# A change to a kernel

A Trainium2 kernel in raw Bass. Each change is traced through the code before it is run; then its result is given, and at the end why.

## The inputs

From the reference program:

~~~python
D_MODEL = 1024
BATCH = 1
SEQ = 512
DEPTH = 2
DEC_BATCH = 1
DEC_SEQ = 64
PAST_LEN = 1024
CHUNK = 64
N_PREV_CHUNKS = 8
N_BAND = N_PREV_CHUNKS + 1
BAND_ROWS = N_PREV_CHUNKS * CHUNK
D_MIX = D_MODEL
HEADS_A = 8
HEAD_DIM_A = 64
WIDTH_A = HEADS_A * HEAD_DIM_A
HEADS_R = 4
HEAD_DIM_R = 128
WIDTH_R = HEADS_R * HEAD_DIM_R
N_PROJ = 3 * WIDTH_A + 4 * WIDTH_R
REL_CLIP = 2 * CHUNK
D_FF = -(-8 * D_MODEL // (3 * 256)) * 256
ROPE_BASE = 10000.0
RMS_EPS = 1e-6
GN_EPS = 1e-5
NEG_INF = -1e30
kernel_name = "hybrid_band_attn_retention_stream_step"
_drawn_inputs = setup_inputs
def setup_inputs(seed: int = 0) -> dict:
    key = jax.random.key(seed)
    ks = jax.random.split(key, 16)
    a_rows = min(BAND_ROWS, PAST_LEN)
    nrm = lambda k, shape, s: jax.random.normal(k, shape, jnp.float32) * s
    return {
        "x_prompt": nrm(ks[0], (BATCH, SEQ, D_MODEL), 1.0),
        "x_sample": nrm(ks[1], (DEC_BATCH, DEC_SEQ, D_MODEL), 1.0),
        "cache_a_k": nrm(ks[2], (DEPTH, DEC_BATCH, a_rows, HEADS_A, HEAD_DIM_A), 1.0),
        "cache_a_v": nrm(ks[3], (DEPTH, DEC_BATCH, a_rows, HEADS_A, HEAD_DIM_A), 1.0),
        "state_ret": nrm(ks[4], (DEPTH, DEC_BATCH, HEADS_R, HEAD_DIM_R, HEAD_DIM_R), 0.5),
        "norm_mix": 1.0 + nrm(ks[5], (DEPTH, D_MODEL), 0.02),
        "w_in": nrm(ks[6], (DEPTH, D_MODEL, N_PROJ), D_MODEL ** -0.5),
        "q_norm": 1.0 + nrm(ks[7], (DEPTH, HEAD_DIM_A), 0.02),
        "k_norm": 1.0 + nrm(ks[8], (DEPTH, HEAD_DIM_A), 0.02),
        "rel_table": nrm(ks[9], (DEPTH, HEADS_A, 2 * REL_CLIP + 1), 0.1),
        "ret_norm": 1.0 + nrm(ks[10], (DEPTH, WIDTH_R), 0.02),
        "w_out": nrm(ks[11], (DEPTH, D_MIX, D_MODEL), D_MIX ** -0.5),
        "norm_ffn": 1.0 + nrm(ks[12], (DEPTH, D_MODEL), 0.02),
        "w_gate": nrm(ks[13], (DEPTH, D_MODEL, D_FF), D_MODEL ** -0.5),
        "w_up": nrm(ks[14], (DEPTH, D_MODEL, D_FF), D_MODEL ** -0.5),
        "w_down": nrm(ks[15], (DEPTH, D_FF, D_MODEL), D_FF ** -0.5),
    }
def setup_inputs(seed=0):
    import zlib
    import numpy as np
    out = dict(_drawn_inputs(seed))
    spreads = {}
    factors = {'q_norm': 8.0,
     'k_norm': 2.693,
     'rel_table': 4.834,
     'ret_norm': 4.476,
     'norm_ffn': 2.759,
     'cache_a_k': 8.0,
     'cache_a_v': 8.0}
    for name, (base, spread) in spreads.items():
        noise = np.random.default_rng([zlib.crc32(name.encode()), seed]).standard_normal(out[name].shape)
        drawn = base * np.exp(spread * noise) if base else spread * noise
        out[name] = __import__('jax').numpy.asarray(drawn.astype(out[name].dtype))
    for name, factor in factors.items():
        out[name] = (out[name] * factor).astype(out[name].dtype)
    return out
~~~

## The kernel

This version passes the check below. Parts that the changes do not touch are left out, as marked.

~~~python
import concourse.bass as bass
from concourse import mybir
from contextlib import ExitStack
F32 = mybir.dt.float32
F32R = mybir.dt.float32r
ALU = mybir.AluOpType
ACT = mybir.ActivationFunctionType
P = 128
DEPTH = 2
D = 1024
KD = D // P
SEQ, DEC = 512, 64
TOK = SEQ + DEC
HALF = TOK // 2
QT = SEQ // P
TT = QT + 1
HA, DA = 8, 64
HR, DR = 4, 128
WA, WR = HA * DA, HR * DR
# ... lines 20 to 23 left out
FT = DFF // P // GROUPS
U_IN = (3 * WA + 4 * WR) // P
U_OUT = D // P
U_LAYER = U_IN + U_OUT + GROUPS * U_OUT
KH = KD // 2
SEVEN = 7
G_PROD = SEVEN * FT
RING = 2
# ... lines 32 to 34 left out
EV = RING + KD
# ... lines 36 to 50 left out
def tok(t):
    return slice(t * P, t * P + rows(t))
# ... lines 53 to 60 left out
def build(nc, x_prompt, x_sample, cache_k, cache_v, state_in, norm_mix, w_in, q_norm, k_norm, rel_table,
# ... lines 62 to 64 left out
    with ctx:
        ROW = TOK * 4
        base = (nc.sbuf_base + 31) // 32 * 32
        A_X = base
        A_MIX = A_X + KD * ROW
        A_SH = A_MIX + 2 * KD * ROW
        A_W = A_SH + 2 * KD * ROW + 2 * FT * ROW
        UNIT = FT * P * 4
        A_ATT = A_W + 3 * RING * UNIT
# ... lines 74 to 76 left out
        def place(name, shape, dt, at):
            return nc.alloc_sbuf_tensor_at(name, shape, dt, offset=at)
        nc.alloc_sbuf_tensor("arena", [P, (A_MISC - base) // 4], F32)
        x = place("x", [P, KD, TOK], F32, A_X)
        mix = place("mix", [P, KD, 2, TOK], F32R, A_MIX)
        qk = place("qk", [P, 2 * WA // P, TOK], F32, A_SH)
# ... lines 83 to 87 left out
        vt = place("vt", [P, 4, TOK], F32, A_SH + 12 * ROW)
        qk_ret = place("qk_ret", [P, 8, TOK], F32, A_SH + 16 * ROW)
        A_T = A_SH + 24 * ROW
        va = place("va", [P, TT, WA], F32, A_T)
# ... lines 92 to 117 left out
        assert A_FIRST + 2 * KD * P * 4 <= A_ACT + 2 * FT * ROW
        mix_sq = qk_ret
        next_sq = place("next_sq", [P, KD, TOK], F32, A_SH)
        SLOT = KH * P * 4
        A_HI = A_W + 4 * SLOT
        A_LO = A_HI + 6 * SLOT
        A_RAW2 = A_MIX + 2 * KD * ROW - 4 * SLOT
        assert A_LO + 6 * SLOT <= A_ATT and 3 * KH * 2 * HROW <= 2 * KD * ROW - 4 * SLOT
# ... lines 126 to 131 stand in the diff
        lo_down = [place(f"lo_down{i}", [P, FT, P], F32R, A_LO + DOWN_AT * i) for i in range(RING)]
        pair_raw = [place(f"pair_raw{i}", [P, 2, 2, KH * P], F32, at) for i, at in enumerate((A_W, A_RAW2))]
        first_raw = place("first_raw", [P, 2, 2, KH * P], F32, A_FIRST)
        A_PAIR = A_ATT + 4 * SLOT
        FACTORS = ("S2", "S1", "A11", "A12", "S3", "S4")
        f_hi = {name: place(f"hi_{name}", [P, KH, P], F32R, A_HI + SLOT * i) for i, name in enumerate(FACTORS)}
        f_lo = {name: place(f"lo_{name}", [P, KH, P], F32R, A_LO + SLOT * i) for i, name in enumerate(FACTORS)}
        f_hi["A22"] = place("hi_A22", [P, KH, P], F32R, A_PAIR)
        f_lo["A22"] = place("lo_A22", [P, KH, P], F32R, A_PAIR + SLOT)
        w_sum = {name: place(f"sum_{name}", [P, KH * P], F32, at) for name, at in (
            ("S1", A_STRIP), ("S2", A_STRIP + SLOT), ("S3", A_PAIR + 2 * SLOT), ("S4", A_PAIR + 3 * SLOT))}
# ... lines 143 to 151 left out
        sc = place("sc", [P, RING, 2, SEQ], F32, A_ATT)
        pt = place("pt", [P, RING, 2, SEQ], F32, A_ATT + RING * 2 * SEQ * 4)
        work = place("work", [P, 3, TOK], F32, A_ATT)
        swap = place("swap", [P, TOK], F32, A_ATT + RING * 2 * SEQ * 4)
        p_ret = place("p_ret", [P, RING, TOK], F32, A_ATT)
        qd = place("qd", [P, RING, TOK - P], F32, A_ATT + RING * TOK * 4)
# ... lines 158 to 163 stand in the diff
        pt_c = place("pt_c", [P, 2, SEQ], F32, A_HI + 2 * SLOT)
        pt_dec = place("pt_dec", [P, SEQ], F32, A_PT + 4 * W_A * 4)
        pt_own = place("pt_own", [P, P], F32, A_LO + 2 * SLOT + 2 * W_A * 4)
        assert 4 * W_A + SEQ <= 2 * RING * SEQ and 2 * SEQ * 4 <= 2 * SLOT and (2 * W_A + P) * 4 <= 2 * SLOT
        sc_dec = sc.rearrange("p r a b -> p r (a b)")
        strip_odd = place("strip_odd", [P, 2, STRIP], F32, A_STRIP)
        strips = (strip_even, strip_odd)
        att = [place(f"att{p}", [P, 2, TOK], F32R, at) for p, at in enumerate((A_T, A_T + 2 * ROW, A_S2, A_STRIP))]
        assert 2 * 2 * ROW <= TT * WA * 4 and 2 * ROW <= RING * STRIP * 4
# ... lines 173 to 178 left out
        inv = sb("inv", [P, TT])
# ... lines 180 to 188 left out
        ps = ctx.enter_context(nc.psum_tensor("ps", [P, 8, 512], F32))
        def sem(name):
            return ctx.enter_context(nc.semaphore(name))
        raw_loaded = [sem(f"raw_loaded{s}") for s in range(RING)]
        hi_done, lo_done, w_used, evacuated = sem("hi_done"), sem("lo_done"), sem("w_used"), sem("evacuated")
# ... lines 194 to 199 left out
        h_hi, h_lo, sq_done, sq_sum = sem("h_hi"), sem("h_lo"), sem("sq_done"), sem("sq_sum")
        half_ps, half_out = sem("half_ps"), sem("half_out")
        rms_stat, rms_root, rms_inv, rms_bcast, rms_row = (sem(n) for n in (
# ... lines 203 to 205 left out
        qk_stat, qk_root, qk_inv, qk_hi, qk_lo, qk_bcast, qk_normed = (sem(n) for n in (
            "qk_stat", "qk_root", "qk_inv", "qk_hi", "qk_lo", "qk_bcast", "qk_normed"))
        ret_ready, tok_ps, tok_evac, g_silu = (sem(n) for n in ("ret_ready", "tok_ps", "tok_evac", "g_silu"))
# ... lines 209 to 216 left out
        qbd_zero, qbd_ready, spread_in_sb, spread_set = sem("qbd_zero"), sem("qbd_ready"), sem("spread_in_sb"), sem("spread_set")
# ... lines 218 to 233 left out
        passed = {e.engine: sem(f"passed_{i}") for i, e in enumerate((nc.gpsimd, nc.scalar, nc.vector, nc.tensor, nc.sync))}
        y_ps, y_out = sem("y_ps"), sem("y_out")
        y_copied = [sem(f"y_copied{i}") for i in range(2)]
        y_last = sem("y_last")
        att_moved = sem("att_moved")
        rows_set = sem("rows_set")
        last_ps, last_x, qk_gains_in = sem("last_ps"), sem("last_x"), sem("qk_gains_in")
# ... lines 241 to 246 stand in the diff
        cos, sin = cst[:, C_COS:C_COS + SEQ], cst[:, C_SIN:C_SIN + SEQ]
        def dense(s):
            return ps[:, 2 * s:2 * s + 2, 0:HALF]
        def halves(ap):
            return ap.rearrange("p (a b) -> p a b", a=2)
        def head_rows(h):
            return slice(DA * (h % 2), DA * (h % 2) + DA)
        def x_count(l, which):
            return U_LAYER * l + (RING if which == 0 else U_IN + EV)
        def wait_apart(eng, *waits):
            for semaphore, count in waits:
                eng.wait_ge(semaphore, count)
            eng.sem_inc(passed[eng.engine], 1)
# ... lines 260 to 265 stand in the diff
        OPERAND.update({name: (sums_b, i) for i, name in enumerate(("T2", "T3", "T4"))})
        FIRST_PAIRS = (("A11", "S1", "A12", "S2", "S4", "S3"), ("A11", "S1", "S2", "A12", "S4", "S3"))
        STEPS = ("A11", "A22", "S2", "S1", "A12", "S3", "S4")
        FACTOR_OF = {"A11": "B11", "A12": "B21", "A22": "T4", "S1": "T1", "S2": "T2", "S3": "T3", "S4": "B22"}
        class Pair:
            def __init__(self, i, off, g):
# ... lines 272 to 296 left out
        ITEMS_A = [(p, tiles) for p in range(PAIRS) for tiles in TILES_A]
        NA = len(ITEMS_A)
        STEPS_A = NA + 2
        FIRST_HALF = 3 * WA // P
# ... lines 301 to 304 left out
        assert FIRST_R == 2 * (UNITS_H - HR)
        NORM_ORDER = [j + 4 * i for j in range(4) for i in range(2)]
        def probs_home(p, tiles):
            return {0: pt_a[p % 2], 2: pt_b, 3: pt_c, QT: pt_dec}[tiles[0]]
        def ahead(k):
            return k % IA == 1 and IA < k < NA
        def opening(k):
            return ahead(k + 1)
        def score_bank(k):
            return 6 if ahead(k) else 2
        def keys_of(tiles):
# ... lines 316 to 322 stand in the diff
            return i % 2 if i < FIRST_R else 6 + i % 2
        def prompt_rows(ap, n):
            dims = [list(d) for d in ap.ap]
            return bass.AP(tensor=ap.tensor, offset=ap.offset, ap=[dims[0], [0, n]] + dims[1:])
        SPARE = HALF
        CUT = 3 * P
# ... lines 329 to 332 left out
        def ret_tok(t):
            return tok(t) if t < QT else LATE
        def tok_rows(group, t):
            return P if group == 2 else rows(t)
        @block.sync
        def _(sp):
            sp.dma_start(cst[:, C_ID:C_ID + P], const[:, C_ID:C_ID + P]).then_inc(ident_in, 16)
            def load(slot, n, src, dst, also=0):
                sp.wait_ge(hi_done, n + 1 + also)
                sp.wait_ge(lo_done, n + 1 + also)
                sp.dma_start(dst[slot][:], src).then_inc(raw_loaded[slot], 16)
            def load_in(l, c, s, also=0):
                load(s, U_LAYER * l + c + s,
                     w_in[l].rearrange("(k p) n -> p k n", p=P)[:, :, bass.ds((c + s) * P, P)], raw_of, also)
            for s in range(KD // 2):
                c = slice(2 * P * s, 2 * P * s + 2 * P)
                sp.dma_start(stage[:, 0:QT, c], x_prompt[0].rearrange("(t p) d -> p t d", p=P)[:, :, c]).then_inc(x_in[s], 16)
                if s == 0:
                    load_in(0, 0, 0, also=1)
                if s:
                    sp.dma_start(stage[0:DEC, QT, c], x_sample[0][:, c]).then_inc(x_rest_in[s - 1], 16)
            for l in range(DEPTH):
# ... lines 355 to 361 stand in the diff
                sp.wait_ge(tok_evac, 3 * TT * l + TT)
                sp.dma_start(nv_prompt[l, 0].rearrange("(t p) h d -> p t (h d)", p=P), va[:, 0:QT, :]).then_inc(va_out, 16)
                sp.dma_start(nv_sample[l, 0].rearrange("p h d -> p (h d)"), va[0:DEC, QT, :]).then_inc(va_out, 16)
                with sp.Fori(VALUES_AT // 2, U_IN // 2) as c2:
                    c = 2 * c2
                    for s in range(2):
                        load_in(l, c, s)
                def load_out(c, s):
                    load(s, U_LAYER * l + FIRST_OUT + c + s,
                         w_out[l].rearrange("(k p) n -> p k n", p=P)[:, :, bass.ds((c + s) * P, P)], raw_of)
# ... lines 372 to 374 left out
                wait_apart(sp, (evacuated, U_LAYER * l + U_IN + EV + 1))
                wait_apart(sp, (att_moved, 16 * PAIRS * (l + 1)))
# ... lines 377 to 383 left out
                for g in range(GROUPS):
# ... lines 385 to 392 left out
                    def load_next(n):
                        old = n.prev().prev()
                        wait_apart(sp, (f_lo_done, made + n.prev().at("A22") + 1))
                        wait_apart(sp, (w_summed, summed + old.count(4, 4)))
                        for i, w in enumerate((w_gate, w_up)):
                            load_pair(n, i, w)
                    if g:
                        wait_apart(sp, (lo_done, before + U_OUT))
                        for i, w in enumerate((w_gate, w_up)):
                            load_pair(Pair(0, 0, g), i, w)
                    if g == 0:
                        wait_apart(sp, (w_used, before + U_OUT))
                    else:
                        wait_apart(sp, (lo_done, before + U_OUT - 1))
# ... lines 407 to 421 left out
                    for s in range(2):
                        wait_apart(sp, (f_lo_done, made + (LAST.at("A22") if s == 0 else G_PROD - 1) + 1))
                        wait_apart(sp, (w_summed, summed + 4 * (FT - 1 + s)))
# ... lines 425 to 429 left out
            for c in range(KD - 1):
                cols = slice(P * c, P * c + P)
                sp.wait_ge(y_copied[0], c + 1)
                sp.dma_start(y_tok[:, :, cols], stage[:, 0:QT, cols]).then_inc(y_out, 16)
                sp.wait_ge(y_copied[1], c + 1)
                sp.dma_start(y_sample[0][:, cols], stage[0:DEC, QT, cols]).then_inc(y_out, 16)
            cols = slice(P * KD - P, P * KD)
            sp.wait_ge(y_copied[0], KD)
            sp.dma_start(y_tok[:, 2:QT, cols], stage[:, 2:QT, cols]).then_inc(y_out, 16)
            sp.wait_ge(y_copied[1], KD)
            sp.dma_start(y_sample[0][:, cols], stage[0:DEC, QT, cols]).then_inc(y_out, 16)
            sp.wait_ge(y_last, 1)
            sp.dma_start(y_prompt[0][0:P, cols], stage[:, 0, cols]).then_inc(y_out, 16)
            sp.wait_ge(y_out, 16 * (2 * KD + 2))
            sp.wait_ge(ka_out, 32 * DEPTH)
            sp.wait_ge(va_out, 32 * DEPTH)
            for s in range(RING):
                sp.wait_ge(st_stored[s], 2 * 16 * HR // RING * DEPTH)
        @block.gpsimd
        def _(pool):
            pool.dma_start(work[0:DEPTH * HA, 2, 0:2 * REL + 1], rel_table.rearrange("l h r -> (l h) r")).then_inc(rel_in, 16)
            at = DEPTH * (KD + WR // P)
            for src in (q_norm, k_norm):
                for half in range(2):
                    pool.dma_start(gain_rows[at:at + DEPTH, DA * half:DA * half + DA], src).then_inc(qk_gains_in, 16)
# ... lines 455 to 460 left out
            for l in range(DEPTH):
# ... lines 462 to 481 left out
                wait_apart(pool, (w_used, U_LAYER * l + RING + 1))
# ... lines 483 to 489 left out
                wait_apart(pool, (qk_normed, 8 * l + 8))
# ... lines 491 to 495 left out
                wait_apart(pool, (tok_evac, 3 * TT * l + 2 * TT))
# ... lines 497 to 504 left out
                for h in range(HR):
                    if h == HR - 1:
                        wait_apart(pool, (w_used, U_LAYER * l + U_IN + RING))
                        wait_apart(pool, (ot_lo, PAIRS * l + PAIRS))
                        for p in range(PAIRS):
                            pool.dma_start(mix[:, p, :, :], att[p][:]).then_inc(att_moved, 16)
# ... lines 511 to 514 left out
        def _(eng):
            def hi(slot, count, n, dst, src):
                eng.wait_ge(raw_loaded[slot], count)
                eng.wait_ge(w_used, n + 1)
                nc.scalar.activation(dst[slot][:], src[slot][:], ACT.Copy).then_inc(hi_done, 1)
            def norm_in(l, which, dst, k):
                eng.wait_ge(evacuated, x_count(l, which) + k + 1)
                nc.scalar.activation(dst[:, k, 0, :], x[:, k, :], ACT.Copy,
                                     scale=gain[:, which * KD + k:which * KD + k + 1]).then_inc(h_hi, 1)
            def square_in(l, which, sq, k):
                eng.wait_ge(evacuated, x_count(l, which) + k + 1)
# ... lines 526 to 532 left out
            def tok_copy(l, group, dst, t):
                eng.wait_ge(tok_ps, 3 * TT * l + TT * group + tok_order(group).index(t) + 1)
                r = tok_rows(group, t)
                nc.scalar.activation(dst[0:r, t, :], ps[0:r, tok_bank(group, t), :], ACT.Copy).then_inc(tok_evac, 1)
# ... lines 537 to 546 left out
            for k in range(KD):
                eng.wait_ge(x_ps, k + 1)
                nc.scalar.activation(x[:, k, HEAD:TOK], ps[:, 5 + 2 * (k % 2), 0:TOK - HEAD], ACT.Copy).then_inc(x_tail, 1)
# ... lines 550 to 558 left out
            for l in range(DEPTH):
# ... lines 560 to 564 left out
                for n in range(8):
                    if n >= 3:
                        unit_hi(n + 1)
                    eng.wait_ge(evacuated, U_LAYER * l + n + EV + 1)
                    nc.scalar.activation(mix_sq[:, n, :], qk[:, n, :], ACT.Square).then_inc(sq_done, 1)
# ... lines 570 to 573 left out
                nc.scalar.activation(qk_root_col[:, 0:SEQ], ps[:, 6, :], ACT.Sqrt, scale=1.0 / DA,
                                     bias=cst[:, C_EPS:C_EPS + 1])
                nc.scalar.activation(qk_root_col[:, SEQ:TOK], ps[:, 7, 0:DEC], ACT.Sqrt, scale=1.0 / DA,
                                     bias=cst[:, C_EPS:C_EPS + 1]).then_inc(qk_root, 1)
                unit_hi(11)
                unit_hi(12)
                eng.wait_ge(spread_in_sb, 16 * l + 16)
                nc.scalar.activation(spread_r[:], spread[:], ACT.Copy).then_inc(spread_set, 1)
                eng.wait_ge(qk_inv, l + 1)
                nc.scalar.activation(qk_hi_row[:], qk_col, ACT.Copy).then_inc(qk_hi, 1)
# ... lines 584 to 595 stand in the diff
                def attn_out(p):
                    eng.wait_ge(pv_done, NA * l + IA * (p + 1))
                    nc.scalar.activation(q_rev[:, p, 0:SEQ].rearrange("p (t q) -> p t q", t=QT),
                                         backwards(ps[:, 6, :].rearrange("p (t q) -> p t q", t=QT), P), ACT.Copy)
                    nc.scalar.activation(q_rev[:, p, SEQ:TOK], backwards(ps[:, 7, 0:DEC], DEC), ACT.Copy).then_inc(ot_out, 1)
                def probs_out(k):
                    p, tiles = ITEMS_A[k]
                    eng.wait_ge(pt_ps, NA * l + k + 1)
                    homes = 2 if tiles[0] == 0 else 1
                    if p >= homes:
                        eng.wait_ge(pv_done, NA * l + IA * (p - homes + 1))
                    home = probs_home(p, tiles)
                    if tiles[0] < QT:
                        w = keys_of(tiles)[-1][1].stop
                        nc.scalar.activation(home[:, :, 0:w], ps[:, 4:6, 0:w], ACT.Copy).then_inc(pt_out, 1)
                    else:
                        nc.scalar.activation(home[:], ps[:, 4, :], ACT.Copy)
                        nc.scalar.activation(pt_own[0:DEC, :], ps[0:DEC, 5, 0:P], ACT.Copy).then_inc(pt_out, 1)
                def exponentials(k):
                    p, tiles = ITEMS_A[k]
# ... lines 616 to 645 left out
                def attn_hi(p):
                    eng.wait_ge(ot_out, HA // 2 * l + p + 1)
                    nc.scalar.activation(att[p][:, 0, :], q_rev[:, p, :], ACT.Copy).then_inc(ot_hi, 1)
                def ret_keys(h):
# ... lines 650 to 653 left out
                    nc.scalar.activation(kd_tok[:, h % 2, 0:QT, :], ps[:, 0, :].rearrange("p (t n) -> p t n", t=QT), ACT.Copy,
                                         scale=cst[:, c:c + 1])
                    nc.scalar.activation(kd_tok[:, h % 2, QT, :], ps[:, 1, 0:P], ACT.Copy,
                                         scale=cst[:, c + HR:c + HR + 1]).then_inc(kd_evac, 1)
                def group_normalise(h):
# ... lines 659 to 661 left out
                    for t in range(TT):
                        last = nc.scalar.activation(o_tok[:, h % 2, t, :], ret_tile(t), ACT.Identity,
                                                    scale=gni[:, t:t + 1], bias=gnb[:, t:t + 1])
# ... lines 665 to 670 left out
                def gate_silu_of(h):
                    eng.wait_ge(evacuated, U_LAYER * l + U_IN - HR + h + EV + 1)
                    nc.scalar.activation(gate[:, h, :], gate[:, h, :], ACT.Silu).then_inc(g_silu, 1)
                def ret_hi(h):
                    eng.wait_ge(w_used, U_LAYER * l + U_IN + RING)
                    eng.wait_ge(or_done, HR * l + h + 1)
                    nc.scalar.activation(mix[:, 4 + h, 0, :], gate[:, h, :], ACT.Copy).then_inc(or_hi, 1)
# ... lines 678 to 706 left out
                def operand_last_hi():
                    c = KD - 1
                    eng.wait_ge(gains_set, 1)
                    eng.wait_ge(evacuated, x_count(l, 1) + c + 1)
                    nc.scalar.activation(sums_a[:, 1:3, c - KH, 0, :], halves(x[:, c, :]), ACT.Copy,
                                         scale=gain[:, KD + c:KD + c + 1]).then_inc(b_hi, 1)
                def operand_last():
                    c = KD - 1
                    eng.wait_ge(gains_set, 1)
                    eng.wait_ge(evacuated, x_count(l, 1) + c + 1)
                    eng.wait_ge(b_lo, (KD + 4) * l + c - 1)
                    nc.scalar.activation(h_f[:, h_row(c), :], x[:, c, :], ACT.Copy, scale=gain[:, KD + c:KD + c + 1]).then_inc(h_set, 1)
# ... lines 719 to 726 left out
                def square_late(c):
                    eng.wait_ge(evacuated, x_count(l, 1) + c + 1)
# ... lines 729 to 731 left out
                def rms_rows(l):
                    eng.wait_ge(rms_bcast, 2 * l + 2)
                    nc.scalar.activation(row_f[:, 0:SEQ], ps[:, 7, :], ACT.Copy)
                    nc.scalar.activation(row_f[:, SEQ:TOK], ps[:, 6, P:P + DEC], ACT.Copy).then_inc(rms_row, 1)
                def sum_hi(t, some, count):
                    eng.wait_ge(t_set, 2 * KH * l + count)
                    nc.scalar.activation(sums_b[:, t, some, 0, :], t_f[:, 1 + t, some, :], ACT.Copy).then_inc(b_hi, 1)
                def factor_hi(g, n, name, free=None):
# ... lines 740 to 747 left out
                    nc.scalar.activation(f_hi[name].rearrange("p k n -> p (k n)"), src, ACT.Copy).then_inc(f_hi_done, 1)
# ... lines 749 to 753 left out
                for c in range(U_OUT):
# ... lines 755 to 758 left out
                    if c == U_OUT - 1:
                        eng.wait_ge(w_used, U_LAYER * l + FIRST_DOWN + RING)
# ... lines 761 to 767 left out
                for g in range(GROUPS):
# ... lines 769 to 771 left out
                    def product_1(n):
# ... lines 773 to 775 left out
                        nc.scalar.activation(p1_f[:, n.par, :], ps[:, BANK_1, 0:HALF], ACT.Copy).then_inc(p1_out, 1)
                    def corner_11(n):
# ... lines 778 to 780 left out
                        nc.scalar.activation(work[:, 0, 0:HALF], ps[:, BANK_1, 0:HALF], ACT.Copy).then_inc(c11_out, 1)
# ... lines 782 to 784 left out
                    def act_high(n):
                        wait_apart(eng, (act_f, nth + n.count(1, 1)))
                        nc.scalar.activation(act[:, bass.ds(n.count(1, 0), 1), 0, :].rearrange("p a b -> p (a b)"), work[:, 2, :],
                                             ACT.Copy).then_inc(act_hi, 1)
# ... lines 789 to 847 left out
                    def y_copy(c):
                        b, cols = 4 + 2 * (c % 2), slice(P * c, P * c + P)
                        eng.wait_ge(y_ps, c + 1)
                        nc.scalar.activation(stage[:, 0:QT, cols], ps[:, b, :].rearrange("p (t n) -> p t n", t=QT),
                                             ACT.Copy).then_inc(y_copied[0], 1)
                        nc.scalar.activation(stage[0:DEC, QT, cols], ps[0:DEC, b + 1, 0:P], ACT.Copy).then_inc(y_copied[1], 1)
# ... lines 854 to 867 left out
                    else:
                        cols = slice(P * KD - P, P * KD)
                        eng.wait_ge(y_rest_ps, 1)
                        nc.scalar.activation(stage[:, 0:2, cols], ps[:, 1, 0:2 * P].rearrange("p (t n) -> p t n", t=2),
                                             ACT.Copy).then_inc(y_rest_copied, 1)
                        eng.wait_ge(y_ps, KD)
                        nc.scalar.activation(stage[:, 2:QT, cols], ps[:, 6, 0:2 * P].rearrange("p (t n) -> p t n", t=2),
                                             ACT.Copy).then_inc(y_copied[0], 1)
                        nc.scalar.activation(stage[0:DEC, QT, cols], ps[0:DEC, 7, 0:P], ACT.Copy).then_inc(y_copied[1], 1)
# ... lines 877 to 879 left out
        def _(dve):
            def lo(slot, n, dst, src, high):
                dve.wait_ge(hi_done, n + RING + 1)
                nc.vector.tensor_tensor(dst[slot][:], src[slot][:], high[slot][:].bitcast(F32), ALU.subtract).then_inc(lo_done, 1)
            def projected(n):
                dve.wait_ge(w_used, n + RING + 1)
            def scaled(n, s, dst):
                projected(n)
                nc.vector.tensor_tensor(halves(dst), dense(s), halves(row_f[:]), ALU.mult).then_inc(evacuated, 1)
            def norm_lo(l, which, dst, k):
                dve.wait_ge(h_hi, KD * l + k + 1)
                nc.vector.scalar_tensor_tensor(dst[:, k, 1, :], x[:, k, :], gain[:, which * KD + k:which * KD + k + 1],
                                               dst[:, k, 0, :].bitcast(F32), ALU.mult, ALU.subtract).then_inc(h_lo, 1)
            def add_square(l, which, sq, k):
# ... lines 894 to 896 left out
                nc.vector.tensor_tensor(sq[:, 0, :], sq[:, 0, :], sq[:, k, :], ALU.add).then_inc(sq_sum, 1)
            def rms_invert(l, which):
                dve.wait_ge(rms_root, 2 * l + which + 1)
                nc.vector.reciprocal(inv[:, 0:QT], root[:, 0:QT])
                nc.vector.reciprocal(inv[0:DEC, QT:TT], root[0:DEC, QT:TT]).then_inc(rms_inv, 1)
# ... lines 902 to 906 left out
            dve.sem_inc(lo_done, RING)
            dve.sem_inc(evacuated, RING)
            nc.vector.memset(row_f[:], 0.0).then_inc(warm_set, 1)
            nc.vector.memset(inv[:], 0.0).then_inc(rows_set, 1)
# ... lines 911 to 914 left out
            def x_copy(k):
                dve.wait_ge(x_head, k + 1)
                nc.vector.tensor_copy(x[:, k, 0:HEAD], ps[:, 4 + 2 * (k % 2), 0:HEAD]).then_inc(evacuated, 1)
# ... lines 918 to 949 left out
            for l in range(DEPTH):
# ... lines 951 to 956 left out
                for n in range(2):
                    scaled(U_LAYER * l + n, n % 2, qk[:, n, :])
                projected(U_LAYER * l + 2)
                nc.vector.tensor_tensor(halves(qk[:, 2, :]), ps[:, 4:6, 0:HALF], halves(row_f[:]), ALU.mult).then_inc(evacuated, 1)
# ... lines 961 to 965 left out
                if l == 0:
                    bias_lines()
                for n in range(3, 12):
                    unit_lo(n + 1)
                    if n == 8:
                        dve.wait_ge(qk_stat, l + 1)
# ... lines 972 to 984 stand in the diff
                    bank = ps[:, half_bank(i), 0:HALF]
                    if half == 0:
                        dve.wait_ge(half_ps, UNITS_H * l + n - FIRST_HALF + 1)
                    else:
                        projected(U_LAYER * l + n)
                    out = evacuated if half else half_out
                    if n < FIRST_HALF + 8:
# ... lines 992 to 994 left out
                        nc.vector.tensor_tensor(dst, bank, rcos[:, c], ALU.mult)
                        swapped = swap[:, c] if i < PRE else vt[:, 0, c]
                        nc.vector.tensor_tensor(swapped[0:H, :], bank[H:P, :], rsin[H:P, c], ALU.mult)
                        nc.vector.tensor_tensor(swapped[H:P, :], bank[0:H, :], rsin[0:H, c], ALU.mult).then_inc(out, 1)
                        dve.wait_ge(*(out, U_LAYER * l + n + EV + 1) if half else (out, UNITS_H * l + n - FIRST_HALF + 1))
                        nc.vector.tensor_tensor(dst, dst, swapped, ALU.add).then_inc(ret_ready, 1)
                    else:
# ... lines 1002 to 1005 left out
                        nc.vector.tensor_tensor(dst, bank, row_f[:, c], ALU.mult).then_inc(out, 1)
                    if half == 0 and i >= PRE and low:
                        unit_lo(n + 1)
                def qk_normalise(i):
# ... lines 1010 to 1012 left out
                    if j < 4:
                        in_pairs = "p (h t q) -> p h t q"
                        tiles = q_rev[:, j, 0:SEQ].rearrange(in_pairs, h=2, q=P)
# ... lines 1016 to 1023 left out
                    last.then_inc(qk_normed, 1)
# ... lines 1025 to 1038 left out
                dve.wait_ge(tok_ps, 3 * TT * l + TT)
                def decode_queries(p):
                    if p == 0:
                        dve.wait_ge(qbd_zero, l + 1)
                        dve.wait_ge(qk_normed, 8 * l + 8)
# ... lines 1044 to 1047 left out
                def add_bias(k):
                    p, tiles = ITEMS_A[k]
# ... lines 1050 to 1070 left out
                def scale_probs(k):
                    p, tiles = ITEMS_A[k]
# ... lines 1073 to 1154 left out
                def gated_lo(h):
                    dve.wait_ge(or_hi, HR * l + h + 1)
                    nc.vector.tensor_tensor(mix[:, 4 + h, 1, :], gate[:, h, :], mix[:, 4 + h, 0, :].bitcast(F32), ALU.subtract).then_inc(or_lo, 1)
                def states(h):
                    H = P // 2
                    dve.wait_ge(dec_st_ps, HR * l + h + 1)
                    nc.vector.scalar_tensor_tensor(st_tmp[:, 1, :], s_in[:, h, :], float(gamma(h) ** DEC), ps[:, 6, SPARE:SPARE + DR],
                                                   ALU.mult, ALU.add).then_inc(st_sum, 1)
# ... lines 1163 to 1203 left out
                def add_to_x(n, s, c):
                    projected(n)
                    xc = x[:, bass.ds(c, 1), :].rearrange("p o (a b) -> p (o a) b", a=2)
                    nc.vector.tensor_tensor(xc, dense(s), xc, ALU.add).then_inc(evacuated, 1)
                PARTS = KD + 4
                def operand(c):
                    dve.wait_ge(evacuated, x_count(l, 1) + c + 1)
# ... lines 1211 to 1245 left out
                def add_late_square(c):
# ... lines 1247 to 1249 left out
                    nc.vector.tensor_tensor(ffn_sq[:, 0, :], ffn_sq[:, 0, :], ffn_sq[:, 1 + c % 2, :], ALU.add).then_inc(sq_sum, 1)
# ... lines 1251 to 1301 left out
                for g in range(GROUPS):
# ... lines 1303 to 1358 left out
                    def add_scaled(n, s, c, count):
                        projected(n)
                        dve.wait_ge(evacuated, n + EV)
# ... lines 1362 to 1364 left out
                        nc.vector.tensor_tensor(xc, work[:, 1, :], xc, ALU.add).then_inc(evacuated, 1)
# ... lines 1366 to 1457 left out
                    def add_last_parts():
                        c, late, early = U_OUT - 1, slice(2 * P, TOK), slice(0, 2 * P)
                        dve.wait_ge(last_ps, 1)
                        dve.wait_ge(evacuated, U_LAYER * l + (FIRST_DOWN + U_OUT * g + c) + EV)
                        nc.vector.tensor_tensor(work[:, 1, late], ps[:, 2, 0:TOK - 2 * P], row_f[:, late], ALU.mult).then_inc(down_scaled, 1)
                        wait_apart(dve, (down_scaled, group_no(l, g) * U_OUT + c + 1))
                        nc.vector.tensor_tensor(x[:, c, late], work[:, 1, late], x[:, c, late], ALU.add).then_inc(last_x, 1)
# ... lines 1465 to 1469 left out
                        nc.vector.tensor_tensor(stage[:, 0:2, cols], ps[:, 4, 0:2 * P].rearrange("p (t n) -> p t n", t=2),
                                                stage[:, 0:2, cols], ALU.add).then_inc(y_last, 1)
# ... lines 1472 to 1487 left out
        def _(pe):
            PASSES = ((0, 0), (0, 1), (1, 0))
# ... lines 1490 to 1503 left out
            def unit(n, slot, nk, src, ready=None, bank=None, midway=None):
                pe.wait_ge(lo_done, n + RING + 1)
                if bank is None:
                    pe.wait_ge(evacuated, n + EV - 1)
                    bank = 2 * slot
# ... lines 1509 to 1518 left out
                last.then_inc(w_used, 1)
# ... lines 1520 to 1526 left out
            def rms_spread(l, which):
                pe.wait_ge(rms_inv, 2 * l + which + 1)
# ... lines 1529 to 1532 left out
            def to_tokens(l, group, tiles, some=range(TT)):
                for t in some:
                    before = [u for u in range(t) if tok_bank(group, u) == tok_bank(group, t)]
                    if before:
                        wait_apart(pe, (tok_evac, 3 * TT * l + TT * group + before[-1] + 1))
                    cols = ret_tok(t) if group == 2 else tok(t)
                    for j in range(4):
                        last = nc.tensor.transpose(ps[0:tok_rows(group, t), tok_bank(group, t), P * j:P * j + P], tiles[:, j, cols], ident)
                    last.then_inc(tok_ps, 1)
            pe.sem_inc(w_used, RING)
# ... lines 1543 to 1552 left out
            def x_tiles(k):
# ... lines 1554 to 1558 left out
                if k >= 2:
                    pe.wait_ge(evacuated, RING + k - 1)
# ... lines 1561 to 1576 left out
            pe.wait_ge(lo_done, RING + 1)
            for k in range(KD):
                pe.wait_ge(h_lo, k + 1)
# ... lines 1580 to 1582 left out
            last.then_inc(w_used, 1)
# ... lines 1584 to 1588 left out
            for l in range(DEPTH):
                def in_unit(n, slot, ready=None):
                    unit(U_LAYER * l + n, slot, KD, mix, ready)
                def mix_ready(k):
                    pe.wait_ge(h_lo, KD * l + k + 1)
                def in_units(a, b):
                    with pe.Fori(a // 2, b // 2) as n2:
                        n = 2 * n2
                        for s in range(2):
                            in_unit(n + s, s)
                if l:
                    in_unit(0, 0, mix_ready)
                in_unit(1, 1)
                rms_sums(l, 0, next_sq if l else mix_sq)
# ... lines 1603 to 1609 stand in the diff
                    for i in range(2):
                        for c in range(4):
                            out = ps[SELW * c:SELW * c + SELW, 6, :] if part.stop == SEQ else ps[SELW * c:SELW * c + SELW, 7, 0:DEC]
# ... lines 1613 to 1629 stand in the diff
                            last = nc.tensor.matmul(ps[:, half_bank(i), 0:HALF], weights(w, n % 2, KD)[:, k, :],
                                                    mix[:, k, part, HALF * half:HALF * half + HALF],
                                                    start=k == 0 and j == 0, stop=k == KD - 1 and j == 2)
                    last.then_inc(w_used if half else half_ps, 1)
                def spread_roots(i):
                    j, b = NORM_ORDER[i], 4 + 2 * (i % 2)
                    if i >= 2:
                        pe.wait_ge(qk_normed, 8 * l + i - 1)
                    w, cut = spread_r[:, P * j:P * j + P], 2 * P if j < 4 else HALF
                    nc.tensor.matmul(ps[:, b, 0:cut], w, qk_part[:, 0:cut], start=True, stop=True)
                    last = nc.tensor.matmul(ps[:, b + 1, 0:TOK - cut], w, qk_part[:, cut:TOK], start=True, stop=True)
                    last.then_inc(qk_bcast, 1)
                for i in range(PRE):
# ... lines 1643 to 1655 stand in the diff
                        spread_roots(2 * i - 1)
                def cache_keys(p):
                    pe.wait_ge(kc_loaded, 16 * PAIRS * l + 16 * (p + 1))
                    if p:
                        pe.wait_ge(s_ps, NA * l + IA * p)
                        pe.wait_ge(ot_out, PAIRS * l + p)
# ... lines 1662 to 1664 left out
                def scores(k):
                    p, tiles = ITEMS_A[k]
                    keys = qk[:, 4 + p, :]
# ... lines 1668 to 1688 left out
                def probs(k):
                    p, tiles = ITEMS_A[k]
# ... lines 1691 to 1703 left out
                def values(k):
                    p, tiles = ITEMS_A[k]
# ... lines 1706 to 1731 left out
                pe.wait_ge(evacuated, U_LAYER * l + FIRST_HALF + EV)
                pe.wait_ge(qk_normed, 8 * l + 2)
                for k in range(STEPS_A):
# ... lines 1735 to 1737 left out
                    if k == 1:
                        pe.wait_ge(tok_evac, 3 * TT * l + TT + 1)
# ... lines 1740 to 1746 left out
                    if k == 0:
                        pe.wait_ge(qk_normed, 8 * l + 8)
                        pe.wait_ge(evacuated, U_LAYER * l + FIRST_HALF + (PRE - 1) // 2 + EV + 1)
                        to_tokens(l, 1, qk[:, 4:8, :], tok_order(1))
                    if k == 1:
                        pe.wait_ge(tok_evac, 3 * TT * l + 2 * TT)
# ... lines 1753 to 1768 left out
                def ret_scores(h):
                    if h:
                        pe.wait_ge(decayed, HR * l + h)
                        pe.wait_ge(evacuated, U_LAYER * l + U_IN - HR + h + EV)
# ... lines 1773 to 1809 left out
                pe.wait_ge(evacuated, U_LAYER * l + U_IN - HR + EV)
# ... lines 1811 to 1818 left out
                for h in range(HR):
# ... lines 1820 to 1823 left out
                    else:
                        pe.wait_ge(tok_evac, 3 * TT * l + 3 * TT - 1)
                    half_unit(FIRST_R + 2 * h)
                    if h == 0:
                        pe.wait_ge(tok_evac, 3 * TT * l + 3 * TT)
# ... lines 1829 to 1840 left out
                pe.wait_ge(evacuated, U_LAYER * l + U_IN + EV)
                pe.wait_ge(lo_done, U_LAYER * l + FIRST_OUT + RING + 1)
# ... lines 1843 to 1847 left out
                pe.wait_ge(lo_done, U_LAYER * l + FIRST_OUT + RING + 2)
# ... lines 1849 to 1851 left out
                passes(6, 0, KD - 1, KD, mix).then_inc(w_used, 1)
                for k in range(KH, KD):
                    last = passes(2, 1, k, KD, mix)
                last.then_inc(w_used, 1)
# ... lines 1856 to 1863 left out
                for g in range(GROUPS):
# ... lines 1865 to 1868 left out
                    def product(n, name, index, bank, start, *waits):
# ... lines 1870 to 1879 left out
                    def first_product(name, bank, start, *waits):
                        if g == 0:
                            waits += ((b_lo, PARTS * l + NEEDS[name]),)
                        product(Pair(0, 0, g), name, FIRST_PAIRS[g].index(name), bank, start, *waits)
# ... lines 1884 to 1900 left out
                    def steps(n, after_first=False):
                        old, bank = n.prev(), BANK_6[n.par]
# ... lines 1903 to 1905 left out
                        product(n, "S2", n.at("S2"), bank, True, *waits)
# ... lines 1907 to 1977 left out
def tables():
    import numpy as np
    half = DR // 2
    inv = (np.float32(10000.0) ** (-np.arange(half, dtype=np.float32) / np.float32(half))).astype(np.float32)
# ... lines 1982 to 1988 left out
    scale = DR ** -0.5
# ... lines 1990 to 2032 left out
~~~

## The check

Each version is built for the chip and then run in the instruction-level simulator with its race detector on. The run must end, and the outputs must be finite and agree with the reference within bounds. A version can fail by a data race, a semaphore race, a deadlock, NaN or inf, wrong values, a read of memory that it has not written, or a refusal by the build. The simulator fills memory that was never written with NaN and refuses most reads of bytes that still belong to an earlier tile.

## Change 1, to the kernel above

~~~diff
--- before.py
+++ after.py
@@ -126,6 +126,9 @@
         raw_of = [place(f"raw_of{i}", [P, KD, P], F32, A_W + 2 * SLOT * i) for i in range(RING)]
         hi_of = [place(f"hi_of{i}", [P, KD, P], F32R, A_HI + 4 * SLOT * i) for i in range(RING)]
         lo_of = [place(f"lo_of{i}", [P, KD, P], F32R, A_LO + 4 * SLOT * i) for i in range(RING)]
+        raw_val = [place(f"raw_val{i}", [P, 2, WA], F32, A_W + 2 * SLOT * i) for i in range(RING)]
+        hi_val = [place(f"hi_val{i}", [P, 2, WA], F32R, A_HI + 4 * SLOT * i) for i in range(RING)]
+        lo_val = [place(f"lo_val{i}", [P, 2, WA], F32R, A_LO + 4 * SLOT * i) for i in range(RING)]
         DOWN_AT = 6 * SLOT - UNIT
         raw_down = [place(f"raw_down{i}", [P, FT, P], F32, at) for i, at in enumerate((A_RAW2, A_W))]
         hi_down = [place(f"hi_down{i}", [P, FT, P], F32R, A_HI + DOWN_AT * i) for i in range(RING)]
@@ -158,6 +161,8 @@
         o_tok = place("o_tok", [P, RING, TT, P], F32, A_ATT + RING * 2 * SEQ * 4)
         s_run = place("s_run", [P, RING, QT - 1, DR], F32, A_ATT + RING * 2 * SEQ * 4 + RING * TT * P * 4)
         assert RING * (2 * TOK - P) <= RING * 2 * SEQ and RING * (TT * P + (QT - 1) * DR) <= RING * 2 * SEQ
+        smp = place("smp", [P, KD, 2 * DEC], F32R, A_ATT + RING * 2 * SEQ * 4 + SEQ * 8)
+        assert RING * 2 * SEQ * 4 >= SEQ * 8 + KD * 2 * DEC * 4 and TOK * 4 <= SEQ * 8
         A_PT, W_A = A_ATT + RING * 2 * SEQ * 4, 3 * P
         pt_a = [place(f"pt_a{i}", [P, 2, W_A], F32, at) for i, at in enumerate((A_PT + 2 * W_A * 4, A_LO + 2 * SLOT))]
         pt_b = place("pt_b", [P, 2, W_A], F32, A_PT)
@@ -241,6 +246,7 @@
         y_rest_ps, y_rest_copied = sem("y_rest_ps"), sem("y_rest_copied")
         mix_gains_in, mix_gains_ps, mix_gains_set, rest_set, x_sample_in, x_head = (sem(n) for n in (
             "mix_gains_in", "mix_gains_ps", "mix_gains_set", "rest_set", "x_sample_in", "x_head"))
+        smp_set = sem("smp_set")
         x_rest_in = [sem(f"x_rest_in{s}") for s in range(1, KD // 2)]
         block = ctx.enter_context(nc.Block())
         ident = cst[:, C_ID:C_ID + P]
@@ -260,6 +266,8 @@
         FIRST_COLS = 2 * P
         FIRST_OUT = U_IN
         VALUES_AT = 3 * WA // P + 8
+        FIRST_VAL = 2 * WA // P
+        VAL_UNITS = WA // P
         FIRST_DOWN = U_IN + U_OUT
         BANK_1, BANK_5, BANK_6 = 4, 5, (3, 0)
         OPERAND = {name: (sums_a, i) for i, name in enumerate(("B11", "B21", "B22", "T1"))}
@@ -316,7 +324,7 @@
             at = [sum(P * (u + 1) for u in tiles[0:i]) for i in range(len(tiles) + 1)]
             return [(t, slice(at[i], at[i + 1])) for i, t in enumerate(tiles)]
         def tok_bank(group, t):
-            return (4 + t % 4, (4, 5, 6, 7, 1)[t], (4, 5, 3, 6, 4)[t])[group]
+            return ((4, 5, 2, 3, 1)[t], (4, 5, 6, 7, 1)[t], (4, 5, 3, 6, 4)[t])[group]
         def tok_order(group):
             return (QT,) + tuple(range(QT)) if group == 1 else tuple(range(TT))
         def half_bank(i):
@@ -355,7 +363,14 @@
                 if l:
                     load_in(l, 0, 0, also=1)
                 load_in(l, 0, 1)
-                with sp.Fori(1, VALUES_AT // 2) as c2:
+                with sp.Fori(1, FIRST_VAL // 2) as c2:
+                    c = 2 * c2
+                    for s in range(2):
+                        load_in(l, c, s)
+                for j in range(VAL_UNITS):
+                    load(j % 2, U_LAYER * l + FIRST_VAL + j,
+                         w_in[l].rearrange("(k p) n -> p k n", p=P)[:, 2 * j:2 * j + 2, 2 * WA:3 * WA], raw_val)
+                with sp.Fori((FIRST_VAL + VAL_UNITS) // 2, VALUES_AT // 2) as c2:
                     c = 2 * c2
                     for s in range(2):
                         load_in(l, c, s)
@@ -584,12 +599,15 @@
                 def half_unit(i):
                     if i % 2 == 0:
                         unit_hi(FIRST_HALF + i // 2 + 1)
+                eng.wait_ge(spread_set, l + 1)
+                eng.wait_ge(rms_inv, 2 * l + 1)
+                for t in range(QT):
+                    eng.wait_ge(tok_ps, 3 * TT * l + t + 1)
+                    nc.scalar.activation(va[:, t, :], ps[:, tok_bank(0, t), :], ACT.Copy, scale=inv[:, t:t + 1]).then_inc(tok_evac, 1)
+                eng.wait_ge(tok_ps, 3 * TT * l + TT)
+                nc.scalar.activation(va[0:DEC, QT, :], vt[0:DEC, 3, 0:WA], ACT.Copy, scale=inv[0:DEC, QT:TT]).then_inc(tok_evac, 1)
                 for i in range(PRE):
                     half_unit(i)
-                    if i == 1:
-                        eng.wait_ge(spread_set, l + 1)
-                        for t in range(TT):
-                            tok_copy(l, 0, va, t)
                 def cache_keys(p):
                     eng.wait_ge(kct_ps, HA // 2 * l + p + 1)
                     nc.scalar.activation(kc_t[:], ps[:, 7, :], ACT.Copy).then_inc(kct_evac, 1)
@@ -972,13 +990,23 @@
                     if n == 10:
                         dve.wait_ge(qk_root, l + 1)
                         nc.vector.reciprocal(qk_col, qk_root_col).then_inc(qk_inv, 1)
-                    scaled(U_LAYER * l + n, n % 2, qk[:, n, :] if n < 8 else vt[:, n - 8, :])
+                    if n == FIRST_VAL - 3:
+                        dve.wait_ge(h_hi, KD * l + KD)
+                        dve.wait_ge(h_lo, KD * l + KD)
+                        nc.vector.tensor_copy(smp.rearrange("p k (a b) -> p k a b", a=2), mix[:, :, :, SEQ:TOK].bitcast(F32)).then_inc(smp_set, 1)
+                    if n < FIRST_VAL:
+                        scaled(U_LAYER * l + n, n % 2, qk[:, n, :])
                 dve.wait_ge(qk_hi, l + 1)
                 nc.vector.tensor_scalar(qk_masked_row, qk_hi_row[:].bitcast(F32), cst[:, C_MASK + 1:C_MASK + 2], None,
                                         ALU.mult).then_inc(qk_masked, 1)
                 dve.wait_ge(qk_masked, l + 1)
                 nc.vector.scalar_tensor_tensor(qk_part[:], qk_col, cst[:, C_MASK:C_MASK + 1], qk_masked_row,
                                                ALU.mult, ALU.add).then_inc(qk_lo, 1)
+                projected(U_LAYER * l + FIRST_VAL + VAL_UNITS - 1)
+                low_part, bank = vt[0:DEC, 3, 0:WA], ps[:, tok_bank(0, QT), :]
+                nc.vector.tensor_copy(low_part, bank[DEC:P, :]).then_inc(evacuated, VAL_UNITS)
+                dve.wait_ge(evacuated, U_LAYER * l + FIRST_VAL + VAL_UNITS + EV)
+                nc.vector.tensor_tensor(low_part, low_part, bank[0:DEC, :], ALU.add).then_inc(tok_ps, 1)
                 def half_unit(i, low=True):
                     n, half = FIRST_HALF + i // 2, i % 2
                     c = slice(HALF * half, HALF * half + HALF)
@@ -1603,7 +1631,29 @@
                 unit(U_LAYER * l + 2, 0, KD, mix, bank=4, midway=lambda: rms_spread(l, 0))
                 in_unit(3, 1)
                 in_units(4, 8)
-                in_unit(8, 0)
+                def value_unit(j):
+                    n, slot = FIRST_VAL + j, j % 2
+                    pe.wait_ge(lo_done, U_LAYER * l + n + RING + 1)
+                    if j == 0:
+                        pe.wait_ge(evacuated, U_LAYER * l + n - 2 + EV + 1)
+                        pe.wait_ge(smp_set, l + 1)
+                    for kk in range(2):
+                        k = 2 * j + kk
+                        for t in range(QT):
+                            if k == 0 and tok_bank(0, t) == 2:
+                                pe.wait_ge(evacuated, U_LAYER * l + n - 1 + EV + 1)
+                            for i, (w, part) in enumerate(PASSES):
+                                last = nc.tensor.matmul(ps[:, tok_bank(0, t), :], mix[:, k, part, tok(t)], (hi_val, lo_val)[w][slot][:, kk, :],
+                                                        start=k == 0 and i == 0, stop=k == KD - 1 and i == 2)
+                            if k == KD - 1:
+                                last.then_inc(tok_ps, 1)
+                        bank = tok_bank(0, QT)
+                        nc.tensor.matmul(ps[:, bank, :], smp[:, k, :], hi_val[slot][:, kk, :],
+                                         start=k == 0, stop=k == KD - 1, skip_group_check=True)
+                        last = nc.tensor.matmul(ps[0:DEC, bank, :], smp[:, k, 0:DEC], lo_val[slot][:, kk, :],
+                                                start=False, stop=k == KD - 1, skip_group_check=True)
+                    last.then_inc(w_used, 1)
+                value_unit(0)
                 pe.wait_ge(const_in, 16)
                 pe.wait_ge(sq_done, 3 * KD * l + 2 * KD)
                 for part in (slice(0, SEQ), slice(SEQ, TOK)):
@@ -1613,17 +1663,17 @@
                             last = nc.tensor.matmul(out, cst[:, C_SEL + SELW * i:C_SEL + SELW * i + SELW],
                                                     mix_sq[:, c + 4 * i, part], start=i == 0, stop=i == 1)
                 last.then_inc(qk_stat, 1)
-                in_unit(9, 1)
-                in_units(10, 12)
+                for j in range(1, VAL_UNITS):
+                    value_unit(j)
                 def half_unit(i):
                     n, half = FIRST_HALF + i // 2, i % 2
                     if half == 0:
                         pe.wait_ge(lo_done, U_LAYER * l + n + RING + 1)
-                    if i < 2:
-                        pe.wait_ge(evacuated, U_LAYER * l + n - 2 + EV + 1)
-                    elif half == 0:
+                    if i == 1:
+                        pe.wait_ge(tok_ps, 3 * TT * l + TT)
+                    elif i and half == 0:
                         pe.wait_ge(half_out, UNITS_H * l + n - FIRST_HALF)
-                    else:
+                    elif i:
                         pe.wait_ge(evacuated, U_LAYER * l + n - 1 + EV + 1)
                     for k in range(KD):
                         for j, (w, part) in enumerate(PASSES):
@@ -1643,13 +1693,10 @@
                     half_unit(i)
                     if i == 0:
                         pe.wait_ge(qk_lo, l + 1)
+                        pe.wait_ge(tok_evac, 3 * TT * l + 2)
                         spread_roots(0)
                         spread_roots(1)
-                    elif i == 1:
-                        pe.wait_ge(evacuated, U_LAYER * l + 11 + EV + 1)
-                        pe.wait_ge(qk_normed, 8 * l + 2)
-                        to_tokens(l, 0, vt)
-                    elif i <= 4:
+                    elif 2 <= i <= 4:
                         if i == 2:
                             pe.wait_ge(tok_evac, 3 * TT * l + TT)
                         spread_roots(2 * i - 2)
~~~

### Trace

1. The diff, hunk by hunk.
- Placements: `raw_val`, `hi_val`, `lo_val` [P,2,512] at the `raw_of`/`hi_of`/`lo_of` addresses; `smp` [P,8,128] F32R at A_ATT+12288.
- Names: semaphore `smp_set`; FIRST_VAL = 8, VAL_UNITS = 4.
- `tok_bank` group 0 becomes (4,5,2,3,1).
- SP: units 8..11 load two k rows of all 512 value columns.
- ACT: `va` comes from PSUM (t = 0..3) and from `vt[0:DEC,3]`, scaled by `inv`, before the PRE half units.
- DVE: `smp` copy at n == 5; `scaled` stops at unit 7; a copy with `evacuated` += 4 and an add with `tok_ps` += 1.
- PE: `value_unit(0..3)` replaces units 8..11; waits in `half_unit` change; `to_tokens(l, 0, vt)` goes.

2. Weight buffers. SLOT = 2048 bytes. `raw_val[i]` is 2*512*4 = 4096 bytes at A_W+4096*i, exactly `raw_of[i]`. `hi_val[i]` is 4096 bytes at A_HI+8192*i, exactly `hi_of[i]`, and `lo_val` matches `lo_of`. The split is written under the old names over [8][128], read as [2][512]. Both are flat contiguous, and the operation is elementwise, so element kk*512+n stays put. For j = 1 the source is k = 2,3, and PE uses k = 2*j+kk = 2,3. Closed.

3. Load counts. `Fori(1, 4)` gives units 2..7, the Python loop 8..11, `Fori(6, 10)` units 12..19: the old 2..19. Slots j%2 equal unit parity since 8 is even. Each load still adds 16 to its slot's `raw_loaded`, behind `hi_done`/`lo_done` at n+1. Counts unchanged.

4. `smp` bytes. It ends at A_ATT+12288+4096 = A_ATT+16384, the end of `pt`. `swap` covers A_ATT+8192..10496 and `work` ends at A_ATT+6912; neither touches it. `pt_a[0]` (11264..14336) and `pt_dec` (14336..16384) do overlap. They are written after `eng.wait_ge(pt_ps, ...)`, which PE raises after the value units that read `smp`. In layer 1 the previous contents are `w_sum` S3 and S4 of the FFN. Their reader on ACT, `factor_hi`, precedes the `norm_in` calls, and DVE waits `h_hi` at KD*l+KD. The placement of `qk_root_col`, `qk_hi_row` and the lines of `bias_lines` is left out.

5. `smp` contents. The view [P,8,2,64] receives `mix[:, :, :, SEQ:TOK]`, also [P,8,2,64]: columns 0..63 are hi, 64..127 lo. The copy waits for all eight hi and lo parts. PE waits `smp_set` l+1 at j == 0. DVE reaches n == 5 needing only `hi_done` for unit 6 and projection of units 3 and 4, all before `value_unit(0)`. No cycle.

6. Arithmetic. For prompt tiles the three PASSES are hi*hi, w-hi*x-lo, w-lo*x-hi, with tokens stationary and 512 value columns moving: one full bank. For samples, rows 0..63 get x-hi*w-hi, rows 64..127 x-lo*w-hi, then rows 0..63 add x-hi*w-lo. Start is set only at k = 0 on the 128-row matmul; bank 1 gets no other start until `half_unit(1)`. The Trainium skill's PSUM page says a later matmul without `first_mm` adds where bits are set, and the first matmul set them in all quadrants. `last_mm` has no effect on that state, so the narrow matmul after stop at k = 7 still adds. The group check is skipped explicitly.

7. Does anything still hold the PSUM banks at `value_unit(0)`? Unit 6 used banks 0,1, unit 7 banks 2,3, unit 2 banks 4,5. The wait for evacuated at n-2+EV+1 = 6+EV+1 covers unit 6 and, with it, unit 2. Before t = 2 (bank 2) the wait is 7+EV+1, covering banks 2 and 3. Statistics use 6 and 7. ACT reads a tile only after its final k = 7 matmul, while PE continues in other banks. Closed.

8. After the value units. `half_unit(0)` uses bank 0, free since unit 6. `spread_roots(0)` writes 4 and 5 after `tok_evac` +2, which is tiles 0 and 1. `spread_roots(1)` writes 6,7 behind `qk_lo`, itself behind ACT's root read. `half_unit(1)` takes bank 1 after `tok_ps` +5, raised by the second DVE reader. `half_unit(2)` waits `half_out` 1; `half_unit(3)` waits 12+EV+1. The dropped `qk_normed` +2 wait served the transposes; `spread_roots(2)` and `(3)` have their own waits for counts 1 and 2.

9. `evacuated`. After unit 7 it is 8+EV. The copy adds 4, giving 12+EV, which the DVE wait names as FIRST_VAL+VAL_UNITS+EV. Half unit 1 then makes 13+EV, as before. Printed ACT waits use n below 8; none needs counts 9..11. Is an increment of 4 on a compute instruction legal? The Trainium skill's overview says compute semaphores go by 1. DVE's `sem_inc(lo_done, RING)` is a sequencer instruction and does not settle it. No printed line shows a refusal; this remains a build risk.

10. `tok_ps` now has two producers, so can a wait be met by the wrong one? PE raises it four times in `value_unit(3)`. DVE raises it after `projected` of unit 11, raised by PE's last matmul, hence after those four. PE's next increments, group 1, come after `half_unit(1)` waited for 5. All increments and waits are ordered. Layer 1 starts from 15 and repeats this.

11. DVE operands. The copy reads PSUM partitions 64..127 and writes SBUF 0..63, starts at quadrant boundaries. The add has one PSUM input, `bank[0:DEC]`, and one SBUF input, at the same partitions. The in-place dependency has the `evacuated` wait between, as the Trainium skill's VectorE page demands of same-engine reads after writes.

12. ACT and `vt`. `inv` is written by `rms_invert`, and ACT waits `rms_inv` 2l+1. Its columns are token tiles, and `inv[0:DEC, QT:TT]` is written. ACT reads `vt[0:DEC,3]` after `tok_ps` +5. Does the later DVE wait on `tok_ps` +5 still protect `vt`? It does not prove ACT's read. However PE waits `tok_evac` +5 before `spread_roots(2)`, so `qk_normed` +8 implies that read is over. Row 0, used for `swapped`, is disjoint from row 3. Pool's possible wait between is left out.

13. Deadlock walk. ACT performs `unit_hi(11)`, `unit_hi(12)` and `qk_hi` before the `va` copies. `unit_hi(12)` needs unit 10 used; PE needs `lo_done` for 10, given by DVE at n == 9. DVE at n == 8 waits `qk_stat`, which needs only `value_unit(0)`, `const_in` and squares 0..7. DVE then issues `qk_lo`, waits unit 11, and frees ACT's fifth copy. ACT reaches `unit_hi(13)` without needing later PE work. No cycle. Removing the `projected` waits of 8..10 leaves `lo` safe, since `hi_done` n implies unit n-2 was used.

14. Weighing. No failure is found in the printed lines. The riskiest new access is the reuse of bank 1: sample sums read twice by DVE, then overwritten by `half_unit(1)`; `pe.wait_ge(tok_ps, 3 * TT * l + TT)` closes it. Residual risks are the increment of 4 and hidden tenants of the `smp` bytes. The forecast is that the version passes.

Verdict before the run: it passes the check (chance of passing: 80 in 100).

### Result

The version read memory that it had not written, or went out of bounds.

~~~text
RuntimeError: Attempt to read data for sbuf tensor raw_of0_80 (id: 38) accessed memory that's potentially conflicting with
  - raw_val0_86 (line 78, 
~~~

## Trying a fix

The message names `raw_of0_80` (id 38) as the tensor being read and `raw_val0_86` as the conflicting tensor; "line 78" belongs to the latter, and the rest is cut. Change 1 placed `raw_val0` separately at A_W, also the address of `raw_of0`. For unit 8, SP's DMA writes `raw_val0`; the high and low split, likely still passed `raw_of`, then reads `raw_of0`. Step 2 compared only addresses and layout, not ownership. `value_unit` would repeat the slip: it reads `hi_val` and `lo_val` after the split wrote `hi_of` and `lo_of`. Here the writer and the reader must use one tensor, so all three names become views, [8][128] regrouped as [2][512]. Defining them once covers every use. The load indexes all three dimensions, which handles and views both accept.

~~~diff
--- before.py
+++ after.py
@@ -127,7 +127,5 @@
         hi_of = [place(f"hi_of{i}", [P, KD, P], F32R, A_HI + 4 * SLOT * i) for i in range(RING)]
         lo_of = [place(f"lo_of{i}", [P, KD, P], F32R, A_LO + 4 * SLOT * i) for i in range(RING)]
-        raw_val = [place(f"raw_val{i}", [P, 2, WA], F32, A_W + 2 * SLOT * i) for i in range(RING)]
-        hi_val = [place(f"hi_val{i}", [P, 2, WA], F32R, A_HI + 4 * SLOT * i) for i in range(RING)]
-        lo_val = [place(f"lo_val{i}", [P, 2, WA], F32R, A_LO + 4 * SLOT * i) for i in range(RING)]
+        raw_val, hi_val, lo_val = ([t.rearrange("p (a b) n -> p a (b n)", a=2) for t in tiles] for tiles in (raw_of, hi_of, lo_of))
         DOWN_AT = 6 * SLOT - UNIT
         raw_down = [place(f"raw_down{i}", [P, FT, P], F32, at) for i, at in enumerate((A_RAW2, A_W))]
@@ -349,5 +347,5 @@
                 sp.wait_ge(hi_done, n + 1 + also)
                 sp.wait_ge(lo_done, n + 1 + also)
-                sp.dma_start(dst[slot][:], src).then_inc(raw_loaded[slot], 16)
+                sp.dma_start(dst[slot][:, :, :], src).then_inc(raw_loaded[slot], 16)
             def load_in(l, c, s, also=0):
                 load(s, U_LAYER * l + c + s,
~~~

Loads, splits and value matmuls now name the same tensors, so no read meets bytes owned by an alias. Element kk*512+n keeps its byte, a view adds no space, and every semaphore count stays. The new risks are the regrouping view itself and a left-out caller of `load` with another rank. The first fault may also hide one in the value path, such as a tenant of the `smp` bytes or a wait. A pass is the likelier outcome. Chance of passing: 77 in 100.

The patched version passed the check.

The run confirms that shared tensors end the refusal, and the check found no second fault behind it; it was not a run on a chip. The views keep every address, order and count, so the patch only quiets the check while the program does the same as before. Nothing is given up. The message shows a read through `raw_of0`; that the splits do that read, and that they write `hi_of` and `lo_of`, rests on left-out lines.

## Why change 1 failed

The deciding rule is the check's own: it refuses most reads of bytes that still belong to another tile, and each `place` call makes a separate tensor, even at an equal address. Before the change, load, split and matmul shared one tensor per buffer. There was no data fault to cure: by the printed addresses and waits, the aliasing would not harm a chip; only the checker objects.

The trace in hindsight. Step 2 went wrong. It wrote "The split is written under the old names over [8][128], read as [2][512]" and closed on flat contiguity. It had stated the fault and assumed that matching bytes were enough.

The diff showed it. `raw_val` appears only at its placement and in the SP load, `hi_val` and `lo_val` only at theirs and in `value_unit`. No printed instruction reads `raw_val`, and none writes the other two.

Step 14 repeated the omission: it found no failure in the printed lines and left the second names out of its residual risks. Step 9 also said that the printed ACT waits use n below 8, but `gate_silu_of` waits with n = U_IN - HR + h, which is 24 and up; that does not change its conclusion that none needs counts 9..11.

Step 9 left the `evacuated` increment of VAL_UNITS = 4 as a build risk. The patched version keeps it, so the build and simulator accept it. The Trainium skill's overview says compute semaphores increment by 1, and a pass settles nothing about the chip. The trace's count and bank steps concern lines that the patched version also keeps.

To carry over. When a change places a second tensor over a live buffer to give it another shape, list the writer and the reader of each new name; under this checker, most reads of bytes written under another placement are refused even if address and layout agree, while a `rearrange` view of the same tensor is accepted.
